# A change to a kernel

A Trainium2 kernel in Tile. Each change is traced through the code before it is run; then its result is given, and at the end why.

## The inputs

From the reference program:

~~~python
D_MODEL = 1024
BATCH = 1
SEQ = 256
DEPTH = 2
GRID_W = 64
N_MIXERS = 2
NA_HEADS = 16
NA_HEAD_DIM = D_MODEL // NA_HEADS
NA_KH = 8
NA_KW = 16
DA_HEADS = 8
DA_HEAD_DIM = D_MODEL // (2 * DA_HEADS)
Q_BLOCK = 128
T5_BUCKETS = 32
T5_MAX_DIST = 128
D_FF = 2816
CONV_WIDTH = 3
PLE_DIM = 256
N_NORMS = 5
N_A_LAYERS = (DEPTH + 1) // 2
N_B_LAYERS = DEPTH // 2
EPS = 1e-6
DEPTH_2 = 1
HG_HEADS = 4
HG_KDIM = 128
HG_VDIM = 128
HG_FDIM = HG_HEADS * HG_KDIM
HG_WIDTH = HG_HEADS * HG_VDIM
CHUNK = 64
MLA_HEADS = 4
Q_LORA = 256
KV_LORA = 128
NOPE_DIM = 128
ROPE_DIM = 64
V_DIM = 128
QK_DIM = NOPE_DIM + ROPE_DIM
MLA_WIDTH = MLA_HEADS * V_DIM
QBLOCK = 128
ROPE_THETA = 10000.0
MIX_WIDTH = HG_WIDTH + MLA_WIDTH
IN_SIZES = (HG_FDIM, HG_FDIM, HG_WIDTH, HG_WIDTH, Q_LORA, KV_LORA, ROPE_DIM)
IN_WIDTH = sum(IN_SIZES)
_drawn_inputs = setup_inputs
def setup_inputs(seed=0):
    out = dict(first_inputs(seed))
    for name, value in second_inputs(seed + 1).items():
        if name != "x":
            out[name + "_2"] = value
    return out
def setup_inputs(seed=0):
    import zlib
    import numpy as np
    out = dict(_drawn_inputs(seed))
    spreads = {}
    factors = {'ffn_conv_b': 3.507,
     'ln_ffn1_2': 8.0,
     'ln_mix_2': 6.291,
     'hg_out_norm_2': 26.36,
     'q_a_norm_2': 8.0,
     'kv_a_norm_2': 24.4,
     'ln_ffn2_2': 27.742,
     'ln_ple_2': 64.0,
     'ln_final_2': 8.238,
     'p_2': 3.441,
     'w_ple_gate_2': 5.162,
     'w_ple_proj_2': 3.444}
    for name, (base, spread) in spreads.items():
        noise = np.random.default_rng([zlib.crc32(name.encode()), seed]).standard_normal(out[name].shape)
        drawn = base * np.exp(spread * noise) if base else spread * noise
        out[name] = __import__('jax').numpy.asarray(drawn.astype(out[name].dtype))
    for name, factor in factors.items():
        out[name] = (out[name] * factor).astype(out[name].dtype)
    return out
~~~

## The kernel

This version passes the check below. Parts that the changes do not touch are left out, as marked.

~~~python
import math
from contextlib import ExitStack
import numpy as np
import concourse.bass as bass
import concourse.tile as tile
from concourse import mybir
from concourse._compat import with_exitstack
F32 = mybir.dt.float32
F32R = mybir.dt.float32r
I32 = mybir.dt.int32
U32 = mybir.dt.uint32
AF = mybir.ActivationFunctionType
# ... lines 13 to 18 stand in the diff
NF = F // 128
EPS = 1e-6
NEG = -1e30
LAMBDA_INIT = 0.8 - 0.6 * math.exp(-0.3)
LEVELS = (64, 32, 16, 8, 4, 2, 1)
COLS = {}
# ... lines 25 to 33 left out
NCOL = _col_layout()
# ... lines 35 to 37 left out
def _t5_bucket_onehot():
    rel = np.arange(-(S - 1), S)
    half, me = 16, 8
# ... lines 41 to 50 left out
def _consts():
    c = np.zeros((128, NCONST), np.float32)
    c[:, C_ID:C_ID + 128] = np.eye(128, dtype=np.float32)
    for ty, (c0, w0) in enumerate(((0, 0), (16, 8), (48, 32))):
        m = np.full((128, 32, 4), NEG, np.float32)
        for p in range(128):
            col = c0 + (p % 64) // 4
            st = min(max(col - 8, 0), 48)
# ... lines 59 to 71 left out
def _mchunks(w, kper=2):
# ... lines 73 to 78 left out
def prep(inp):
# ... lines 80 to 82 left out
    pt = np.concatenate([g["p"], g["p_2"]], 0).reshape(3, S, 2, 128)
# ... lines 84 to 91 left out
    cols = np.zeros((128, NCOL), np.float32)
    def put(name, a):
        cols[:, COLS[name]:COLS[name] + a.shape[1]] = a
# ... lines 95 to 126 left out
    hd, fr = i // 32, i % 32
    qcols = np.concatenate([192 * h + i for h in range(4)] + [192 * hd + 128 + fr, 192 * hd + 160 + fr])
    o["qup"] = _mchunks(g["w_q_up_2"][0][:, qcols])
    kcols = np.concatenate([256 * h + i for h in range(4)] + [256 * h + 128 + i for h in range(4)])
# ... lines 131 to 140 stand in the diff
    xtp = ctx.enter_context(tc.tile_pool(name="xtp", bufs=1))
    big = ctx.enter_context(tc.tile_pool(name="big", bufs=1))
    wraw = ctx.enter_context(tc.tile_pool(name="wraw", bufs=2))
    wsp = ctx.enter_context(tc.tile_pool(name="wsp", bufs=NS))
    wk = ctx.enter_context(tc.tile_pool(name="wk", bufs=1))
    sm = ctx.enter_context(tc.tile_pool(name="sm", bufs=4))
    ps = ctx.enter_context(tc.tile_pool(name="ps", bufs=2, space=PSUM))
    dram = ctx.enter_context(tc.tile_pool(name="dram", bufs=1, space=bass.MemoryType.DRAM))
# ... lines 149 to 195 stand in the diff
            n = A[name].shape[2]
            for i in range(nsub):
                subs.append((len(chunks), i, n // nsub, i == nsub - 1))
            chunks.append(A[name][r])
    def wdma():
# ... lines 201 to 214 stand in the diff
        W["next"] += 1
        lows.append((lo[:, :m], src, f32(hi)[:, :m], last))
    def prep_lo():
        lo, src, hi, last = lows.pop(0)
# ... lines 219 to 231 stand in the diff
        while W["next"] <= i:
            prep()
        while len(lows) > W["next"] - 1 - i:
# ... lines 235 to 241 stand in the diff
    def split_g(hi, lo, src, g):
        act.activation(hi, src, AF.Copy, scale=g)
        dve.scalar_tensor_tensor(lo, src, g, f32(hi), ALU.mult, ALU.subtract)
# ... lines 245 to 250 left out
    class Rows(list):
        def __init__(self, *a):
# ... lines 253 to 261 stand in the diff
            self.korder = korder or list(range(len(lhs)))
            self.kper = len(lhs) // nsub
            self.nb = (width + 511) // 512
            self.acc = [None, None]
            self.got = {}
            self.n = [0, 0]
        def mm(self, c, h):
            if isinstance(self.lhs, Rows):
                self.lhs.wait(h)
# ... lines 271 to 291 stand in the diff
            if self.n[h] == nk:
                add(self.epi(h, self.acc[h]))
# ... lines 294 to 309 left out
    def s_chunk(p, xt):
        xt.wait(0, 1)
        for b in range(2):
            w = take()
            for k in range(8):
# ... lines 315 to 321 stand in the diff
        rs = sm.tile([128, 8], F32, tag="rs", name="rs")
        dve.tensor_scalar(ms[:, :n], ss, 1.0 / dim, EPS, ALU.mult, ALU.add)
# ... lines 324 to 334 left out
        act.activation(junk, src, AF.Square, scale=RD, accum_out=ss[:, n:n + 1])
# ... lines 336 to 346 left out
    def norm_T(h, ss, gi, xt, perm=False):
        rs = rstd2(ss)
        dg = w1([128, 128], "dg")
# ... lines 350 to 373 stand in the diff
        for n in range(2):
# ... lines 375 to 380 stand in the diff
        ss = sm.tile([128, 2], F32, tag="ss", name="ss")
        for n in range(2):
            sl = slice(512 * n, 512 * n + 512)
            dve.scalar_tensor_tensor(x[:, h, sl], mg[:, sl], rs, x[:, h, sl], ALU.mult, ALU.add)
            sq_half(ss, n, x[:, h, sl])
        yield
        yield from norm_T(h, ss, gi, xt)
    def epi_add(h, acc, scale, gi, xt):
        ss = sm.tile([128, 2], F32, tag="ss", name="ss")
        for n in range(2):
# ... lines 391 to 406 stand in the diff
    def ffn_in(i, xt):
        G = [p for n in range(NF // 2) for p in slot_xt([n])]
        ready = [None] * NF
        def epi(j, p):
            gt, val = p[:, :S], p[:, S:]
            ga = w1([128, S], "ga")
            if i < 2:
                cw, cb = COLS[f"conv_w{i}"] + j, COLS[f"conv_b{i}"] + j
                taps = [cols[:, cw + NF * t:cw + NF * t + 1] for t in range(3)]
                cv = w1([128, S], "cv")
                act.activation(cv, gt, AF.Identity, scale=taps[1], bias=cols[:, cb:cb + 1])
                dve.scalar_tensor_tensor(cv[:, 1:], gt[:, :S - 1], taps[0], cv[:, 1:], ALU.mult, ALU.add)
                dve.scalar_tensor_tensor(cv[:, :S - 1], gt[:, 1:], taps[2], cv[:, :S - 1], ALU.mult, ALU.add)
                yield
                act.activation(ga, cv, AF.Gelu_apprx_tanh)
# ... lines 422 to 432 stand in the diff
        return ready
    def ple_load(i):
        pt = w2([128, 512], "pt")
        pool.dma_start(out=pt, in_=A["pT"][i])
        ph = wk.tile([128, 512], F32R, tag="pth", name="pth", bufs=1)
        pl = wk.tile([128, 512], F32R, tag="ptl", name="ptl", bufs=1)
        split(ph, pl, pt)
        r = Rows((ph[:, S * k:S * k + S], pl[:, S * k:S * k + S]) for k in range(2))
        r.half = [True, True]
        return r
    def ple_proj(lhs):
        pp = [slot(11 + h, [128, D], name="pp") for h in range(2)]
# ... lines 445 to 450 stand in the diff
    def softmax_max(src, bias, n, sc=1.0):
        mx = sm.tile([128, 1], F32, tag="mx", name="mx", bufs=8)
        t = w1([128, S], "sct")
        dve.tensor_tensor_reduce(
            out=t[:, :n], in0=src, in1=bias, op0=ALU.add, op1=ALU.max, scale=1.0, scalar=-3.0e38, accum_out=mx
# ... lines 456 to 459 left out
    def softmax_exp(e, t, nm, n, rsum, sc=1.0):
        act.activation(e, t[:, :n], AF.Exp, bias=nm, scale=sc, accum_out=rsum)
    def na_load():
        raw = [w4([128, 4, 141], "rpbraw") for _ in range(2)]
        mk = w2([128, 384], "namask")
        pool.dma_start(out=mk, in_=A["consts"][:, C_NA:C_NA + 384])
        rp = A["rpbF"]
        for g in range(2):
            for hh in range(2):
                for pr in range(4):
                    src = bass.AP(
                        tensor=rp.tensor, offset=rp.offset + (8 * g + 2 * pr + hh) * 465 + 108,
                        ap=[[1, 16], [31, 4], [1, 141]],
                    )
                    pool.dma_start(out=raw[g][64 * hh:64 * hh + 64, pr, :], in_=src)
        return raw, mk
    def na_bias(raw, mk, bm):
        for pr in range(8):
            for ty in range(3):
                v = raw[pr // 4][:, pr % 4, :]
                rv = bass.AP(tensor=v.tensor, offset=v.offset + 124 + 8 * ty, ap=[list(v.ap[0]), [-1, 32], [-31, 4]])
                dve.tensor_tensor(
                    bm[ty][:, pr, :].rearrange("p (j i) -> p j i", i=4), rv,
                    mk[:, 128 * ty:128 * ty + 128].rearrange("p (j i) -> p j i", i=4), ALU.add,
                )
            yield
    def v_stage(xt, after=None):
        V = [slot(4 + h, [128, D], name=f"v{h}") for h in range(2)]
# ... lines 488 to 493 stand in the diff
        MStage(xt, D, 8, epi).run(lead=8)
        return V
    def qk_evac(p):
# ... lines 497 to 502 stand in the diff
        V2 = slot(7, [128, D], name="v3")
# ... lines 504 to 508 left out
        V = v_stage(xt)
# ... lines 510 to 518 stand in the diff
                    pe.matmul(
                        sc[r, 128 * c:128 * c + 128], qk[r, 64 * c:64 * c + 64], qk[r, S + k0:S + k0 + 128],
# ... lines 521 to 523 left out
            e = w2([128, 512], "e0")
            rsum = sm.tile([128, 4], F32, tag="rsum4", name="rsum4")
# ... lines 526 to 546 stand in the diff
                    pe.matmul(
                        ov[64 * hh:64 * hh + 64, 64 * c:64 * c + 64], vs[vw][:, d0:d0 + 64],
                        pts[:, 128 * c + 64 * hh:128 * c + 64 * hh + 64], start=True, stop=True,
# ... lines 550 to 562 stand in the diff
        tb = sm.tile([32, 8], F32, tag="t5", name="t5", bufs=1)
# ... lines 564 to 574 stand in the diff
            raw = w4([128, 2, 384], "t5raw")
            pool.dma_start(
# ... lines 577 to 589 stand in the diff
        sv = sm.tile([128, 2], F32, tag="lams", name="lams", bufs=1)
        dve.tensor_reduce(sv, pr, AX.X, ALU.add)
        yield
        act.activation(sv, sv, AF.Exp)
        yield
        dve.tensor_tensor(nl, sv[:, 1:2], sv[:, 0:1], ALU.subtract)
        dve.tensor_scalar(nl, nl, -LAMBDA_INIT, None, ALU.add)
        dve.tensor_scalar(sgl, cols[:, COLS["subln"]:COLS["subln"] + 1], 1.0 - LAMBDA_INIT, None, ALU.mult)
    def layer1_attn(xt):
        bt = [slot(6 + n, [128, 2, 384], name="t5b") for n in range(4)]
        add(t5_bias(bt))
        V = v_stage(xt)
# ... lines 602 to 608 stand in the diff
            yield
            rsum = sm.tile([128, 2], F32, tag="rsum2", name="rsum2")
            o0 = 128 - 128 * qb
            es = []
            for m in range(2):
                e = w1([128, S], "e1")
# ... lines 615 to 620 stand in the diff
            dve.tensor_tensor(rr[:, 1:2], rr[:, 1:2], nl, ALU.mult)
# ... lines 622 to 628 stand in the diff
            pts = w1([128, S], "pts")
            act.activation(pts, pt[:, :S], AF.Copy)
            yield
            o = pt[:, 256:384]
# ... lines 633 to 642 left out
            on = w1([128, 128], "on")
            dve.tensor_scalar(on, o, rs[:, 0:1], None, ALU.mult)
            yield
# ... lines 646 to 664 stand in the diff
        dve.tensor_scalar(ang, ang, cst[:, C_FX:C_FX + 1], None, ALU.mult)
        magic = 12582912.0
        dve.tensor_scalar(n, ang, 1.0 / (2.0 * math.pi), magic, ALU.mult, ALU.add)
        dve.tensor_scalar(n, n, magic, None, ALU.subtract)
        c1 = 6.28125
        c2 = float(np.float32(np.round((2 * math.pi - c1) * 2.0 ** 20) / 2.0 ** 20))
        c3 = 2 * math.pi - c1 - c2
        for c in (c1, c2, c3):
            dve.scalar_tensor_tensor(ang, n, -c, ang, ALU.mult, ALU.add)
        lim = 3.1415925
        dve.tensor_scalar(ang, ang, lim, -lim, ALU.min, ALU.max)
        yield
        act.activation(cs[:, 1, :], ang, AF.Sin)
        dve.tensor_scalar(n, ang, -1.0, None, ALU.mult)
        dve.tensor_tensor(n, n, ang, ALU.max)
        dve.tensor_scalar(n, n, -1.0, math.pi / 2, ALU.mult, ALU.add)
        yield
        act.activation(cs[:, 0, :], n, AF.Sin)
    def lower_bound():
        c0 = COLS["lb"]
        mx = sm.tile([128, 4], F32, tag="lbm", name="lbm", bufs=1)
        t = sm.tile([128, 8], F32, tag="lbe", name="lbe", bufs=1)
        dve.tensor_tensor(mx, cols[:, c0:c0 + 4], cols[:, c0 + 4:c0 + 8], ALU.max)
        for r in range(2):
            dve.tensor_tensor(t[:, 4 * r:4 * r + 4], cols[:, c0 + 4 * r:c0 + 4 * r + 4], mx, ALU.subtract)
        act.activation(t, t, AF.Exp)
        yield
        dve.tensor_tensor(mx, t[:, 0:4], t[:, 4:8], ALU.add)
        dve.reciprocal(mx, mx)
        dve.tensor_tensor(lb[:, 0:4], t[:, 0:4], mx, ALU.mult)
        dve.tensor_scalar(lb[:, 4:8], lb[:, 0:4], -1.0, 1.0, ALU.mult, ALU.add)
# ... lines 696 to 705 left out
    def mixer(xt):
# ... lines 707 to 716 left out
        QN = slot(5, [128, 4, S], name="qn")
        qa = slot(6, [128, 4, S], name="qr")
        QR, AX_ = qa[:, 0:2, :], qa[:, 2:4, :].rearrange("p a (b t) -> p (a b) t", b=2)
        KN = slot(7, [128, 4, S], name="kn")
        MV = slot(8, [128, 2, 512], name="mv")
        AT = slot(9, [128, 8, 128], name="at")
        pool.memset(AT, 0.0)
        ct = [slot(11, [128, 3, S], F32R, "cth"), slot(12, [128, 3, S], F32R, "ctl")]
        cT = [(ct[0][:, k, :], ct[1][:, k, :]) for k in range(3)]
        krt = slot(14, [128, 2, S], name="krt")
        ready = [None] * 8
        cq = w4([128, 2, 448], "cq")
        st = dict(c=0, v=0, ct=None)
        def epi_c(h, acc):
            act.activation(cq[:, h, :], acc[0][:, :448], AF.Copy)
            ss = sm.tile([128, 2], F32, tag="ss", name="ss")
# ... lines 733 to 738 stand in the diff
            dve.tensor_scalar(cq[:, h, 0:256], cq[:, h, 0:256], rs[:, 0:1], None, ALU.mult)
            dve.tensor_scalar(cq[:, h, 256:384], cq[:, h, 256:384], rs[:, 1:2], None, ALU.mult)
            krs = w1([128, 256], "krs")
            for t in range(2):
                dve.tensor_copy(
                    krs[:, 128 * t:128 * t + 128].rearrange("p (a b) -> p a b", a=4),
# ... lines 745 to 751 stand in the diff
            for t in range(2):
                pe.transpose(pk[:, 128 * t:128 * t + 128], krs[:, 128 * t:128 * t + 128], ident)
            for k in range(3):
                c0 = COLS["qan"] + k
# ... lines 756 to 761 stand in the diff
                t1, t2 = w1([128, S], "kr"), w1([128, S], "kr")
                rope_apply(t1, t2, krt[:, 0, :], krt[:, 1, :])
                yield
                dve.tensor_copy(krt[:, 0, :], t1)
                dve.tensor_copy(krt[:, 1, :], t2)
# ... lines 767 to 775 stand in the diff
        for h in range(2):
            for m in (mc, mv):
# ... lines 778 to 796 stand in the diff
                    mm3(p[:, S * j:S * j + S], part(w[k], slice(None), sl), cT[k], k == 0, k == 1)
# ... lines 798 to 800 left out
            if b < 4:
# ... lines 802 to 829 stand in the diff
        flat = lambda t: t.rearrange("p a t -> p (a t)")
        for hd in range(4):
            act.activation(B[:, hd, :], B[:, hd, :], AF.Ln, scale=lb[:, 4 + hd:5 + hd], bias=lb[:, hd:hd + 1])
            dve.tensor_tensor_scan(B[:, hd, :], ones, B[:, hd, :], 0.0, ALU.mult, ALU.add)
        yield
        NL = len(LEVELS)
        Es = {}
        def exps(hs):
            E = w4([128, 4 * S], "lvl")
            nb = 4 * S // (2 * hs)
# ... lines 840 to 845 left out
            return E
        def fold(E, hs):
            vw = lambda t: t.rearrange("p (n two h) -> p n two h", two=2, h=hs)
            ev = vw(E)
            dve.tensor_tensor(ev[:, :, 1, :], ev[:, :, 1, :], vw(flat(HQ))[:, :, 1, :], ALU.mult)
# ... lines 851 to 857 stand in the diff
                    if E is not None:
                        a, b = E[:, o0:o0 + 128], E[:, o0:o0 + 128]
                    else:
                        a = HK[:, hd, 128 * h:128 * h + 128]
                        b = HQ[:, hd, 128 * h:128 * h + 128]
# ... lines 863 to 868 stand in the diff
        for n, hs in enumerate(sizes):
            nxt = exps(sizes[n + 1]) if n + 1 < len(sizes) else None
            yield
# ... lines 872 to 889 stand in the diff
                o = ov[h][:, 128 * hd:128 * hd + 128]
                pe.matmul(o, AT[:, 2 * hd + h, :], HV[:, h, 128 * hd:128 * hd + 128], start=True, stop=h == 0)
                if h:
                    pe.matmul(o, AX_[:, hd, :], HV[:, 0, 128 * hd:128 * hd + 128], start=False, stop=True)
# ... lines 894 to 900 stand in the diff
            for hd in range(4):
# ... lines 902 to 914 stand in the diff
        scale = float(192 ** -0.5)
# ... lines 916 to 922 stand in the diff
        pe.matmul(sc, QR[ro, 1, ql], krt[ro, 1, :nk], start=False, stop=True, tile_position=(32 * hd, 0))
        yield
        cm = cst[:, C_CM + 128 - 128 * qb:C_CM + 256]
        st, nm = softmax_max(sc, cm, nk, scale)
        e = w1([128, S], "e1")
        rsum = sm.tile([128, 1], F32, tag="rsum1", name="rsum1")
        softmax_exp(e[:, :nk], st, nm, nk, rsum, scale)
        yield
        rr = sm.tile([128, 1], F32, tag="rr1", name="rr1")
        dve.reciprocal(rr, rsum)
        dve.tensor_scalar(e[:, :nk], e[:, :nk], rr, None, ALU.mult)
        yield
        for kb in range(qb + 1):
            pe.transpose(t[:, 256 + 128 * kb:384 + 128 * kb], e[:, 128 * kb:128 * kb + 128], ident)
        pts = w1([128, S], "pts")
        act.activation(pts[:, :nk], t[:, 256:256 + nk], AF.Copy)
        yield
        for kb in range(qb + 1):
# ... lines 941 to 946 stand in the diff
# ... lines 947 to 949 left out
        plan(f"pp{i}")
# ... lines 951 to 968 left out
    cols = const.tile([128, NCOL], F32, name="cols")
# ... lines 970 to 977 left out
    sp.dma_start(out=x[:, 0, :], in_=A["x"][:, 0, :])
# ... lines 979 to 983 left out
    def first(h, xt):
# ... lines 985 to 988 left out
# ... lines 989 to 1006 stand in the diff
        xt = new_xt()
        pl = ple_load(i)
        MStage(lhs, D, 8, lambda h, acc: epi_post(h, acc, gp, 5 * i + 2, xt)).run(skew=3)
        pp = ple_proj(pl)
# ... lines 1011 to 1021 stand in the diff
        MStage(G, D, 22, lambda h, acc: epi_post(h, acc, gp, 5 * i + 4, xt2)).run(skew=6)
        dump(f"xf{i}", x)
        xt = new_xt()
        def after(h, ss, gi=5 * (i + 1), xt=xt):
            yield from norm_T(h, ss, gi, xt)
        MStage(xt2, D, 8, lambda h, acc: epi_gate(h, acc, pp, after)).run(lead=8)
        if i == 1:
            drain()
        dump(f"xp{i}", x)
    G = ffn_in(2, xt)
    xt = new_xt()
    MStage(G, D, 22, lambda h, acc: epi_add(h, acc, 0.5, 11, xt)).run(skew=6)
    dump("xb1", x)
    lhs = mixer(xt)
    xt = new_xt()
    pl = ple_load(2)
    MStage(lhs, D, 8, lambda h, acc: epi_add(h, acc, 1.0, 12, xt), [4, 5, 6, 7, 0, 1, 2, 3]).run(skew=3)
    pp = ple_proj(pl)
    drain()
# ... lines 1041 to 1046 left out
    def after(h, ss):
        rs = rstd2(ss)
        yield
        for n in range(2):
            sl = slice(512 * n, 512 * n + 512)
# ... lines 1052 to 1055 left out
    drain()
# ... lines 1057 to 1074 left out
~~~

## The check

Each version is built for the chip and then run in the instruction-level simulator with its race detector on. The run must end, and the outputs must be finite and agree with the reference within bounds. A version can fail by a data race, a semaphore race, a deadlock, NaN or inf, wrong values, a read of memory that it has not written, or a refusal by the build. The simulator fills memory that was never written with NaN and refuses most reads of bytes that still belong to an earlier tile. Tile gives a tile its slot at its first write; tiles of one tag take their slots in the order in which the code first writes them, while other ready work may be reordered; a deadlock over slots is found when the kernel is built.

## Change 1, to the kernel above

~~~diff
--- before.py
+++ after.py
@@ -13,6 +13,7 @@
 ALU = mybir.AluOpType
 AX = mybir.AxisListType
 PSUM = bass.MemoryType.PSUM
+SBUF = bass.MemoryType.SB
 S = 256
 D = 1024
 F = 2816
@@ -131,10 +132,99 @@
     o["kvup"] = _mchunks(g["w_kv_up_2"][0][:, kcols], 1)
     o["wo2"] = _mchunks(np.concatenate([g["w_out_2"][0][512:], g["w_out_2"][0][:512]], 0))
     return {k: np.ascontiguousarray(v) for k, v in o.items()}
+class Model:
+    LAT = 0.08
+    def __init__(self):
+        self.clk = dict(PE=0.0, ACT=0.0, DVE=0.0, POOL=0.0, SP=0.0, DMA=0.0)
+        self.seen, self.slots, self.born = {}, {}, {}
+        self.fin = 0.0
+    def tile(self, pool, bufs, shape, dt, tag, name):
+        t = pool.tile(shape, dt, tag=tag, name=name, bufs=bufs)
+        live = self.slots.setdefault((id(pool), tag), [])
+        live.append(t.tensor.name)
+        if len(live) > bufs:
+            old = live.pop(0)
+            self.born[t.tensor.name] = max(
+                [self.born.get(old, 0.0)] + [v[k] for v in self.seen.get(old, {}).values() for k in ("w", "r")]
+            )
+        return t
+    @staticmethod
+    def key(ap):
+        row = ap.ap[0][0]
+        lo = ap.offset % row
+        return ap.tensor.name, (lo, lo + 1 + sum(abs(s) * (n - 1) for s, n in list(ap.ap)[1:] if s > 0))
+    def op(self, eng, dur, outs, ins, lag=0.0):
+        t = self.clk[eng]
+        for aps, kinds in ((ins, ("w",)), (outs, ("w", "r"))):
+            for ap in aps:
+                name, (lo, hi) = self.key(ap)
+                t = max(t, self.born.get(name, 0.0))
+                whole = ap.space == PSUM
+                for (a, b), v in self.seen.get(name, {}).items():
+                    if whole or (a < hi and lo < b):
+                        for k in ("w", "r") if whole else kinds:
+                            t = max(t, v[k] + (self.LAT if v["e" + k] != eng else 0.0))
+        fin = t + dur
+        if lag:
+            self.clk[eng] = self.clk[eng] + 0.06
+        else:
+            self.clk[eng] = fin
+        for aps, k in ((ins, "r"), (outs, "w")):
+            for ap in aps:
+                name, r = self.key(ap)
+                v = self.seen.setdefault(name, {}).setdefault(r, dict(w=0.0, r=0.0, ew=eng, er=eng))
+                if fin + lag > v[k]:
+                    v[k], v["e" + k] = fin + lag, eng if not lag else "DMA"
+        self.fin = max(self.fin, fin + lag)
+class Engine:
+    def __init__(self, eng, key, model):
+        self.eng, self.k, self.m = eng, key, model
+    def __getattr__(self, name):
+        f = getattr(self.eng, name)
+        def call(*a, **kw):
+            r = f(*a, **kw)
+            outs = [kw[k] for k in ("out", "accum_out") if isinstance(kw.get(k), bass.AP)]
+            rest = list(a)
+            if "out" not in kw:
+                outs.insert(0, rest.pop(0))
+            ins = [v for v in rest if isinstance(v, bass.AP)]
+            ins += [v for k, v in kw.items() if k not in ("out", "accum_out") and isinstance(v, bass.AP)]
+            self.m.op(self.k, *self.cost(name, outs, [i for i in ins if i.space in (PSUM, SBUF)], kw))
+            return r
+        return call
+    def cost(self, name, outs, ins, kw):
+        free = lambda ap: math.prod(ap.shape[1:])
+        n = max(free(ap) for ap in outs + ins)
+        ps = any(ap.space == PSUM for ap in outs + ins)
+        if name == "dma_start":
+            outs_ = [o for o in outs if o.space == SBUF]
+            start = max(self.m.clk["DMA"], self.m.clk[self.k])
+            self.m.clk["DMA"] = start + outs[0].shape[0] * n * 4 / 330e3
+            return 0.06 if self.k != "POOL" else 1.0, outs_, ins, 2.0 + self.m.clk["DMA"] - self.m.clk[self.k]
+        if self.k == "PE":
+            n = free(ins[1])
+            dur = n / 2400 * (1 if ins[1].dtype == F32R and n >= 256 else 4) + 0.003
+        elif self.k == "ACT":
+            small = sum(1 for ap in ins if free(ap) == 1 and n > 1) + (len(outs) > 1)
+            dur = ((61 if ps else 112) + n) / 1200 + 0.093 * small
+        elif self.k == "DVE":
+            rate = 1.0
+            if name == "reciprocal":
+                rate = 8.0
+            elif name == "tensor_tensor_scan":
+                rate = 2.0
+            elif name in ("tensor_scalar", "tensor_copy") and not ps:
+                rate = 0.5
+            dur = (66 + n * rate) / 960
+        else:
+            dur = 0.464 if name == "tensor_tensor" else 0.1 + n * 1e-3
+        return dur, outs, ins
 @with_exitstack
 def body(ctx: ExitStack, tc: tile.TileContext, A: dict, out: bass.AP, dbg=None):
     nc = tc.nc
-    pe, act, dve, pool, sp = nc.tensor, nc.scalar, nc.vector, nc.gpsimd, nc.sync
+    M = Model()
+    pe, act, dve = Engine(nc.tensor, "PE", M), Engine(nc.scalar, "ACT", M), Engine(nc.vector, "DVE", M)
+    pool, sp = Engine(nc.gpsimd, "POOL", M), Engine(nc.sync, "SP", M)
     NS = 8
     const = ctx.enter_context(tc.tile_pool(name="const", bufs=1))
     res = ctx.enter_context(tc.tile_pool(name="res", bufs=1))
@@ -149,47 +239,74 @@
     ctx.enter_context(tc.manual_schedule())
     def dump(name, ap):
         if dbg is not None and name in dbg:
-            while fg:
-                q()
+            drain()
             pool.dma_start(out=dbg[name], in_=ap)
     def f32(ap):
         return ap.bitcast(F32)
-    def psa():
-        return ps.tile([128, 512], F32, tag="a", name="psa", bufs=4)
-    def pss():
-        return ps.tile([128, 512], F32, tag="s", name="pss", bufs=2)
-    def pst():
-        return ps.tile([128, 512], F32, tag="t", name="pst", bufs=2)
+    banks = dict(a=[0.0] * 4, s=[0.0] * 2, t=[0.0] * 2)
+    def bank(tag):
+        return M.tile(ps, len(bank0[tag]), [128, 512], F32, tag, f"ps{tag}")
+    bank0 = {k: tuple(v) for k, v in banks.items()}
+    def can(tag, n=1):
+        free = sorted(banks[tag])
+        return len(free) >= n and free[n - 1] <= M.clk["PE"] + SLACK
+    def claim(tag):
+        banks[tag].remove(min(banks[tag]))
+        return bank(tag)
+    def get(*tags):
+        while not all(can(t, tags.count(t)) for t in tags):
+            yield 0.5
+        return [claim(t) for t in tags]
+    def get_now(*tags):
+        until(lambda: all(len(banks[t]) >= tags.count(t) for t in tags))
+        return [claim(t) for t in tags]
+    def put(*tags):
+        for t in tags:
+            banks[t].append(M.fin)
     def slot(n, shape, dt=F32, name="g"):
-        return big.tile(shape, dt, tag=f"g{n}", name=name)
+        return M.tile(big, 1, shape, dt, f"g{n}", name)
     def w4(shape, name, dt=F32):
-        return wk.tile(shape, dt, tag="w4", name=name, bufs=3)
+        return M.tile(wk, 3, shape, dt, "w4", name)
     def w2(shape, name, dt=F32):
-        return wk.tile(shape, dt, tag="w2", name=name, bufs=4)
+        return M.tile(wk, 4, shape, dt, "w2", name)
     def w1(shape, name, dt=F32):
-        return wk.tile(shape, dt, tag="w1", name=name, bufs=8)
+        return M.tile(wk, 8, shape, dt, "w1", name)
     def gain_bc(i):
         t = wk.tile([128, D], F32, tag="gbc", name="gbc", bufs=1)
         pool.dma_start(out=t, in_=A["gains"][i:i + 1, :].broadcast_to([128, D]))
         return t
     fg = []
-    def add(gen, wait=1):
-        fg.append([gen, wait])
-    def q(n=1):
-        for _ in range(n):
+    SLACK = 0.3
+    def add(gen):
+        fg.append([gen, M.clk["PE"]])
+    def step(f):
+        M.fin = 0.0
+        try:
+            w = next(f[0])
+        except StopIteration:
+            fg.remove(f)
+            return
+        f[1] = max(M.fin, M.clk["PE"] + w if w else 0.0)
+    def q():
+        moved = True
+        while moved:
+            moved = False
             for f in list(fg):
-                f[1] -= 1
-                if f[1] <= 0:
-                    try:
-                        f[1] = next(f[0]) or 1
-                    except StopIteration:
-                        fg.remove(f)
-            wtick()
-    def drain(gens=None):
-        while fg:
-            q()
+                if f[1] <= M.clk["PE"] + SLACK:
+                    step(f)
+                    moved = True
+        fill(M.clk["PE"] + SLACK)
+    def until(cond):
+        while not cond():
+            assert fg
+            f = min(fg, key=lambda f: f[1])
+            M.clk["PE"] = max(M.clk["PE"], f[1])
+            fill(f[1])
+            step(f)
+    def drain():
+        until(lambda: not fg)
     chunks, subs = [], []
-    W = dict(next=0, use=0, freed=0, pend=0, dma=0)
+    W = dict(next=0, use=0, freed=0, dma=0)
     raws, parts, lows = {}, {}, []
     def plan(name, rows=None, nsub=2):
         for r in range(A[name].shape[0]) if rows is None else rows:
@@ -201,14 +318,14 @@
         r = W["dma"]
         if r < len(chunks):
             n = chunks[r].shape[-1]
-            raws[r] = wraw.tile([128, 2048], F32, tag="raw", name="raw")
+            raws[r] = M.tile(wraw, 2, [128, 2048], F32, "raw", "raw")
             sp.dma_start(out=raws[r][:, :n], in_=chunks[r])
             W["dma"] += 1
     def prep():
         i = W["next"]
         r, k, m, last = subs[i]
-        hi = wsp.tile([128, 1024], F32R, tag="hi", name="hi")
-        lo = wsp.tile([128, 1024], F32R, tag="lo", name="lo")
+        hi = M.tile(wsp, NS, [128, 1024], F32R, "hi", "hi")
+        lo = M.tile(wsp, NS, [128, 1024], F32R, "lo", "lo")
         src = raws[r][:, m * k:m * k + m]
         act.activation(hi[:, :m], src, AF.Copy)
         parts[i] = (hi[:, :m], lo[:, :m])
@@ -219,13 +336,14 @@
         dve.tensor_tensor(lo, src, hi, ALU.subtract)
         if last:
             wdma()
-    def wtick():
-        if lows:
-            prep_lo()
-        if W["next"] < len(subs) and W["next"] - W["freed"] < NS:
-            prep()
-        W["freed"] += W["pend"]
-        W["pend"] = 0
+    def fill(t):
+        while True:
+            if lows and M.clk["DVE"] <= t:
+                prep_lo()
+            elif W["next"] < len(subs) and W["next"] - W["freed"] < NS and len(lows) < 2 and M.clk["ACT"] <= t:
+                prep()
+            else:
+                return
     def take():
         i = W["use"]
         W["use"] += 1
@@ -235,7 +353,7 @@
             prep_lo()
         return parts.pop(i)
     def done():
-        W["pend"] += 1
+        W["freed"] += 1
     def split(hi, lo, src):
         act.activation(hi, src, AF.Copy)
         dve.tensor_tensor(lo, src, f32(hi), ALU.subtract)
@@ -253,9 +371,7 @@
             super().__init__(*a)
             self.half = [False, False]
         def wait(self, *halves):
-            while not all(self.half[h] for h in halves):
-                assert fg
-                q()
+            until(lambda: all(self.half[h] for h in halves))
     class MStage:
         def __init__(self, lhs, width, nsub, epilogue, korder=None):
             self.lhs, self.w, self.nsub, self.epi = lhs, width, nsub, epilogue
@@ -271,21 +387,21 @@
             if c not in self.got:
                 self.got[c] = [take(), 0]
             if self.acc[h] is None:
-                self.acc[h] = [psa() for _ in range(self.nb)]
+                self.acc[h] = get_now(*["a"] * self.nb)
             (hi, lo), _ = self.got[c]
             bw = self.w // self.nb
             nk = len(self.lhs)
             for kk in range(self.kper):
                 k = self.korder[c * self.kper + kk]
-                while self.lhs[k] is None or (callable(self.lhs[k]) and self.lhs[k](h) is None):
-                    assert fg
-                    q()
+                until(lambda: self.lhs[k] is not None and not (callable(self.lhs[k]) and self.lhs[k](h) is None))
                 l = self.lhs[k](h) if callable(self.lhs[k]) else self.lhs[k]
                 st = part(l, slice(None), slice(128 * h, 128 * h + 128))
                 self.n[h] += 1
                 for n in range(self.nb):
                     sl = slice(kk * self.w + n * bw, kk * self.w + (n + 1) * bw)
                     mm3(self.acc[h][n][:, :bw], st, (hi[:, sl], lo[:, sl]), self.n[h] == 1, self.n[h] == nk)
+                    if n + 1 < self.nb or kk + 1 < self.kper:
+                        q()
             self.got[c][1] += 1
             if self.got[c][1] == 2:
                 done()
@@ -315,7 +431,7 @@
                 mm3(p[:, S * b:S * b + S], part(w, slice(None), slice(128 * k, 128 * k + 128)), xt[k], k == 0, k == 7)
                 if k == 7:
                     done()
-                if k % 4 == 3 and not (b == 1 and k == 7):
+                if k % 2 == 1 and not (b == 1 and k == 7):
                     q()
     def rstd(ss, n, dim):
         ms = sm.tile([128, 8], F32, tag="ms", name="ms")
@@ -350,24 +466,27 @@
         dve.tensor_scalar(dg, ident, rs[:, 0:1], None, ALU.mult)
         yield
         c0 = COLS["gain"] + 8 * gi
-        for b in range(2):
-            p = pss() if b == 0 else pst()
-            for j in range(4):
-                k = 4 * b + j
-                pe.matmul(p[:, 128 * j:128 * j + 128], x[:, h, 128 * k:128 * k + 128], dg, start=True, stop=True)
-            for j in range(4):
-                k = 4 * b + j
-                hi, lo = xt[k]
-                src = p[:, 128 * j:128 * j + 128]
-                if perm:
-                    src = src.rearrange("p (r c) -> p r c", r=2)
-                    hi = hi.rearrange("p (c r) -> p r c", r=4)[:, 2 * h:2 * h + 2, :]
-                    lo = lo.rearrange("p (c r) -> p r c", r=4)[:, 2 * h:2 * h + 2, :]
-                else:
-                    hi = hi[:, 128 * h:128 * h + 128]
-                    lo = lo[:, 128 * h:128 * h + 128]
-                split_g(hi, lo, src, cols[:, c0 + k:c0 + k + 1])
+        p = yield from get("s", "t")
+        for k in range(8):
+            o = p[k % 2][:, 128 * (k // 2):128 * (k // 2) + 128]
+            pe.matmul(o, x[:, h, 128 * k:128 * k + 128], dg, start=True, stop=True)
+        for k in range(8):
+            hi, lo = xt[k]
+            src = p[k % 2][:, 128 * (k // 2):128 * (k // 2) + 128]
+            if perm:
+                src = src.rearrange("p (r c) -> p r c", r=2)
+                hi = hi.rearrange("p (c r) -> p r c", r=4)[:, 2 * h:2 * h + 2, :]
+                lo = lo.rearrange("p (c r) -> p r c", r=4)[:, 2 * h:2 * h + 2, :]
+            else:
+                hi = hi[:, 128 * h:128 * h + 128]
+                lo = lo[:, 128 * h:128 * h + 128]
+            split_g(hi, lo, src, cols[:, c0 + k:c0 + k + 1])
+        put("s", "t")
         xt.half[h] = True
+        if perm and h == 0:
+            xt.half[0] = None
+        elif perm:
+            xt.half[0] = True
     def epi_post(h, acc, gp, gi, xt):
         ss = sm.tile([128, 2], F32, tag="ss", name="ss")
         mg = w4([128, D], "mg")
@@ -375,6 +494,7 @@
             sl = slice(512 * n, 512 * n + 512)
             sq_half(ss, n, acc[n])
             dve.tensor_tensor(mg[:, sl], acc[n], gp[:, sl], ALU.mult)
+        put("a", "a")
         yield
         rs = rstd2(ss)
         yield
@@ -391,16 +511,19 @@
             sl = slice(512 * n, 512 * n + 512)
             dve.scalar_tensor_tensor(x[:, h, sl], acc[n], scale, x[:, h, sl], ALU.mult, ALU.add)
             sq_half(ss, n, x[:, h, sl])
+        put("a", "a")
         yield
         yield from norm_T(h, ss, gi, xt)
     def epi_gate(h, acc, pp, after):
         ss = sm.tile([128, 2], F32, tag="ss", name="ss")
+        sg = [w2([128, 512], "sg") for _ in range(2)]
+        for n in range(2):
+            act.activation(sg[n], acc[n], AF.Sigmoid)
+        put("a", "a")
         for n in range(2):
             sl = slice(512 * n, 512 * n + 512)
-            sg = w2([128, 512], "sg")
-            act.activation(sg, acc[n], AF.Sigmoid)
-            dve.tensor_tensor(sg, sg, pp[h][:, sl], ALU.mult)
-            dve.tensor_tensor(x[:, h, sl], x[:, h, sl], sg, ALU.add)
+            dve.tensor_tensor(sg[n], sg[n], pp[h][:, sl], ALU.mult)
+            dve.tensor_tensor(x[:, h, sl], x[:, h, sl], sg[n], ALU.add)
             sq_half(ss, n, x[:, h, sl])
         yield
         yield from after(h, ss)
@@ -422,11 +545,12 @@
             else:
                 act.activation(ga, gt, AF.Silu)
             dve.tensor_tensor(ga, ga, val, ALU.mult)
+            put("st"[j % 2])
             yield
             split(G[j][0], G[j][1], ga)
             ready[j] = G[j]
         for j in range(NF):
-            p = pss() if j % 2 else pst()
+            p, = get_now("st"[j % 2])
             s_chunk(p, xt)
             add(epi(j, p))
             q()
@@ -445,6 +569,7 @@
         def epi(h, acc):
             for n in range(2):
                 act.activation(pp[h][:, 512 * n:512 * n + 512], acc[n], AF.Copy)
+            put("a", "a")
             yield
         MStage(lhs, D, 2, epi).run()
         return pp
@@ -488,6 +613,7 @@
         def epi(h, acc):
             for n in range(2):
                 act.activation(V[h][:, 512 * n:512 * n + 512], acc[n], AF.Copy)
+            put("a", "a")
             if h and after:
                 after()
             yield
@@ -497,6 +623,7 @@
         qk = w2([128, 512], "qk")
         dve.tensor_scalar(qk[:, :S], p[:, :S], 0.125, None, ALU.mult)
         act.activation(qk[:, S:], p[:, S:], AF.Copy)
+        put("a")
         return qk
     def layer0_attn(xt, bm):
         V1 = slot(6, [128, D], name="v2")
@@ -510,9 +637,11 @@
         oT = slot_xt(range(4))
         ready = [None] * 8
         win = [(0, 0, 0), (32, 2, 1), (96, 3, 1), (128, 1, 2)]
-        def pair(pr, qk):
+        def pair(pr, p):
             vs = [V[0], V[1], V1, V2]
-            sc = pss()
+            qk = qk_evac(p)
+            yield
+            sc, = yield from get("s")
             for c, (k0, _, _) in enumerate(win):
                 for hh in range(2):
                     r = slice(64 * hh, 64 * hh + 64)
@@ -526,21 +655,23 @@
             for c, (_, _, ty) in enumerate(win):
                 t, nm = softmax_max(sc[:, 128 * c:128 * c + 128], bm[ty][:, pr, :], 128)
                 softmax_exp(e[:, 128 * c:128 * c + 128], t, nm, 128, rsum[:, c:c + 1])
-            yield 2
+            put("s")
+            yield
             rr = sm.tile([128, 4], F32, tag="rr4", name="rr4")
             dve.reciprocal(rr, rsum)
             for c in range(4):
                 sl = slice(128 * c, 128 * c + 128)
                 dve.tensor_scalar(e[:, sl], e[:, sl], rr[:, c:c + 1], None, ALU.mult)
             yield
-            pt = pst()
+            pt, = yield from get("t")
             for c in range(4):
                 sl = slice(128 * c, 128 * c + 128)
                 pe.transpose(pt[:, sl], e[:, sl], ident)
             pts = w2([128, 512], "pts")
             act.activation(pts, pt, AF.Copy)
-            yield
-            ov = pst()
+            put("t")
+            yield
+            ov, = yield from get("t")
             for c, (_, vw, _) in enumerate(win):
                 for hh in range(2):
                     d0 = 128 * pr + 64 * hh
@@ -550,13 +681,14 @@
                     )
             hi, lo = (t.rearrange("p (r c) -> p r c", r=4) for t in oT[pr])
             split(hi, lo, ov[:, :S].rearrange("p (c r) -> p r c", r=4))
+            put("t")
             ready[pr] = oT[pr]
         for pr in range(8):
-            p = psa()
+            p, = get_now("a")
             s_chunk(p, xt)
             if pr == 0:
                 shift()
-            add(pair(pr, qk_evac(p)), 2)
+            add(pair(pr, p))
             q()
         return ready
     def t5_table():
@@ -564,11 +696,12 @@
         oh = w2([32, 512], "oh")
         pool.dma_start(out=tb, in_=A["t5"])
         pool.dma_start(out=oh, in_=A["oh"])
-        yield 8
-        p = psa()
+        yield 10.0
+        p, = yield from get("a")
         pe.matmul(p[:8, :], tb, oh, start=True, stop=True)
         rev = w2([8, 512], "rev")
         dve.tensor_copy(rev, p[:8, :])
+        put("a")
         pool.dma_start(out=t5scr, in_=rev)
     def t5_bias(bt):
         for n in range(4):
@@ -577,13 +710,13 @@
                 out=raw,
                 in_=bass.AP(tensor=t5scr.tensor, offset=t5scr.offset + 1024 * n, ap=[[1, 128], [512, 2], [1, 384]]),
             )
-            yield 3
+            yield
             rv = bass.AP(tensor=raw.tensor, offset=raw.offset + 383, ap=[list(raw.ap[0]), [384, 2], [-1, 384]])
             dve.tensor_copy(bt[n], rv)
     def lam_full():
         lt = w1([128, 256], "lam")
         pool.dma_start(out=lt, in_=A["lam"].broadcast_to([128, 256]))
-        yield 4
+        yield 6.0
         pr = w1([128, 2, 64], "lamp")
         lv = lt.rearrange("p (a b d) -> p a b d", a=2, b=2)
         dve.tensor_tensor(pr, lv[:, :, 0, :], lv[:, :, 1, :], ALU.mult)
@@ -602,7 +735,7 @@
         oT = slot_xt(range(4))
         ready = [[None, None] for _ in range(8)]
         def unit(hd, qb, qk):
-            sc = [pss(), pss()]
+            sc = yield from get("s", "s")
             for m in range(2):
                 r = slice(64 * m, 64 * m + 64)
                 pe.matmul(sc[m][:, :S], qk[r, 128 * qb:128 * qb + 128], qk[r, S:], start=True, stop=True)
@@ -615,6 +748,7 @@
                 t, nm = softmax_max(sc[m][:, :S], bt[hd // 2][:, hd % 2, o0:o0 + S], S)
                 softmax_exp(e, t, nm, S, rsum[:, m:m + 1])
                 es.append(e)
+            put("s", "s")
             yield
             rr = sm.tile([128, 2], F32, tag="rr2", name="rr2")
             dve.reciprocal(rr, rsum)
@@ -622,7 +756,7 @@
             dve.tensor_scalar(es[1], es[1], rr[:, 1:2], None, ALU.mult)
             dve.scalar_tensor_tensor(es[0], es[0], rr[:, 0:1], es[1], ALU.mult, ALU.add)
             yield
-            pt = pst()
+            pt, = yield from get("t")
             for kb in range(2):
                 sl = slice(128 * kb, 128 * kb + 128)
                 pe.transpose(pt[:, sl], es[0][:, sl], ident)
@@ -646,19 +780,24 @@
             pe.transpose(pt[:, 384:], on, ident)
             sl = slice(128 * qb, 128 * qb + 128)
             split_g(oT[hd][0][:, sl], oT[hd][1][:, sl], pt[:, 384:], sgl)
+            put("t")
             ready[hd][qb] = oT[hd]
+        def head(hd, p):
+            qk = qk_evac(p)
+            yield
+            add(unit(hd, 0, qk))
+            yield 2.0
+            add(unit(hd, 1, qk))
         for hd in range(8):
-            p = psa()
+            p, = get_now("a")
             s_chunk(p, xt)
-            qk = qk_evac(p)
-            add(unit(hd, 0, qk), 2)
-            add(unit(hd, 1, qk), 4)
+            add(head(hd, p))
             q()
         return [(lambda h, r=r: r[h]) for r in ready]
     def rope_tables():
         pi = w1([128, S], "posi", I32)
         pool.dma_start(out=pi, in_=A["pos"].broadcast_to([128, S]))
-        yield 4
+        yield 6.0
         ang = w1([128, S], "ang")
         n = w1([128, S], "angn")
         dve.tensor_copy(ang, pi)
@@ -733,6 +872,7 @@
             junk = w1([128, 256], "junk1")
             act.activation(junk, acc[0][:, :256], AF.Square, scale=1.0 / 16, accum_out=ss[:, 0:1])
             act.activation(junk[:, :128], acc[0][:, 256:384], AF.Square, scale=128 ** -0.5, accum_out=ss[:, 1:2])
+            put("a")
             yield
             rs = rstd(ss, 2, 1)
             yield
@@ -745,7 +885,7 @@
                     cq[:, h, 384 + 32 * t:416 + 32 * t].unsqueeze(1).broadcast_to([128, 4, 32]),
                 )
             yield
-            pq, pk = pss(), pst()
+            pq, pk = yield from get("s", "t")
             hs = slice(128 * h, 128 * h + 128)
             for k in range(3):
                 pe.transpose(pq[:, 128 * k:128 * k + 128], cq[:, h, 128 * k:128 * k + 128], ident)
@@ -756,6 +896,7 @@
                 split_g(cT[k][0][:, hs], cT[k][1][:, hs], pq[:, 128 * k:128 * k + 128], cols[:, c0:c0 + 1])
             for t in range(2):
                 act.activation(krt[:, t, hs], pk[:, 128 * t:128 * t + 128], AF.Copy)
+            put("s", "t")
             st["c"] += 1
             if st["c"] == 2:
                 yield
@@ -767,9 +908,11 @@
                 st["ct"] = True
         def epi_v(h, acc):
             act.activation(HV[:, h, :], acc[0], AF.Copy)
+            put("a")
             yield
         def epi_g(h, acc):
             act.activation(HG[:, h, :], acc[0], AF.Silu)
+            put("a")
             st["g"] = st.get("g", 0) + 1
             yield
         mc, mv = MStage(xt, 448, 4, epi_c), MStage(xt, 512, 4, epi_v)
@@ -778,19 +921,19 @@
                 for c in range(4):
                     m.mm(c, h)
         for hd in range(4):
-            p = psa()
+            p, = get_now("a")
             s_chunk(p, xt)
             act.activation(HQ[:, hd, :], p[:, :S], AF.Copy)
             act.activation(B[:, hd, :], p[:, S:], AF.Sigmoid)
             act.activation(HK[:, hd, :], p[:, S:], AF.Sigmoid, scale=-1.0)
+            put("a")
             dve.tensor_scalar(HK[:, hd, :], HK[:, hd, :], lb[:, 4 + hd:5 + hd], None, ALU.mult)
             q()
         add(hgrn(HQ, HK, B, HV, HG, AT, AX_, ones, masks, ready, st))
-        while st["ct"] is None:
-            q()
+        until(lambda: st["ct"] is not None)
         w = [take(), take()]
         for b in (4, 0, 2):
-            p = psa()
+            p, = get_now("a")
             for j in range(2):
                 for k in range(2):
                     sl = slice(128 * (b + j), 128 * (b + j) + 128)
@@ -802,28 +945,31 @@
                 act.activation(QN[:, b:b + 2, :].rearrange("p a t -> p (a t)"), p, AF.Copy)
             else:
                 rope_apply(QR[:, 0, :], QR[:, 1, :], p[:, :S], p[:, S:])
+            put("a")
             q()
         w = take()
         for b in range(0, 4, 2):
-            p = psa()
+            p, = get_now("a")
             for j in range(2):
                 mm3(p[:, S * j:S * j + S], part(w, slice(None), slice(128 * (b + j), 128 * (b + j) + 128)), cT[2],
                     True, True)
             act.activation(KN[:, b:b + 2, :].rearrange("p a t -> p (a t)"), p, AF.Copy)
+            put("a")
             q()
         for h in range(2):
-            p = psa()
+            p, = get_now("a")
             mm3(p, part(cT[2], slice(None), slice(128 * h, 128 * h + 128)), part(w, slice(None), slice(512, 1024)),
                 True, True)
             if h:
                 done()
             act.activation(MV[:, h, :], p, AF.Copy)
+            put("a")
             q()
         oTm = slot_xt([10, 13])
         mready = [[None, None] for _ in range(4)]
         for hd in range(4):
             for qb in range(2):
-                add(mla(hd, qb, QN, QR, KN, MV, krt, oTm, mready), 1 + 2 * (2 * hd + qb))
+                add(mla(hd, qb, QN, QR, KN, MV, krt, oTm, mready))
         MStage(xt, 512, 4, epi_g).run()
         return [(lambda h, k=k: ready[k]) for k in range(4)] + [(lambda h, r=r: r[h]) for r in mready]
     def hgrn(HQ, HK, B, HV, HG, AT, AX_, ones, masks, ready, st):
@@ -851,7 +997,7 @@
             dve.tensor_tensor(ev[:, :, 0, :], ev[:, :, 0, :], vw(flat(HK))[:, :, 0, :], ALU.mult)
         def scores(E, li):
             for g in range(2):
-                p = pss()
+                p, = yield from get("s")
                 for j in range(4):
                     hd, h = (4 * g + j) // 2, j % 2
                     o0 = S * hd + 128 * h
@@ -863,6 +1009,7 @@
                     pe.matmul(p[:, 128 * j:128 * j + 128], a, b, start=True, stop=True)
                 mk = masks[:, li:li + 1, :].broadcast_to([128, 4, 128])
                 dve.copy_predicated(AT[:, 4 * g:4 * g + 4, :], mk, p.rearrange("p (a t) -> p a t", a=4))
+                put("s")
         sizes = (128,) + LEVELS
         E = exps(sizes[0])
         yield
@@ -872,18 +1019,19 @@
             fold(E, hs)
             yield
             if n == 0:
-                p = pss()
+                p, = yield from get("s")
                 for hd in range(4):
                     pe.matmul(p[:, 128 * hd:128 * hd + 128], E[:, S * hd:S * hd + 128],
                               E[:, S * hd + 128:S * hd + 256], start=True, stop=True)
                 act.activation(flat(AX_), p, AF.Copy)
+                put("s")
             else:
-                scores(E, n - 1)
+                yield from scores(E, n - 1)
             yield
             E = nxt
-        scores(None, NL)
-        yield
-        ov = [pss() for _ in range(2)]
+        yield from scores(None, NL)
+        yield
+        ov = yield from get("s", "s")
         ss = sm.tile([128, 8], F32, tag="ss8", name="ss8")
         for h in range(2):
             for hd in range(4):
@@ -894,7 +1042,7 @@
                 junk = w1([128, 128], "junk1")
                 act.activation(junk, o, AF.Square, accum_out=ss[:, 4 * h + hd:4 * h + hd + 1])
         while st.get("g", 0) < 2:
-            yield
+            yield 1.0
         rs = rstd(ss, 8, 128)
         yield
         for h in range(2):
@@ -902,13 +1050,15 @@
                 sl = slice(128 * hd, 128 * hd + 128)
                 dve.scalar_tensor_tensor(HG[:, h, sl], ov[h][:, sl], rs[:, 4 * h + hd:4 * h + hd + 1], HG[:, h, sl],
                                          ALU.mult, ALU.mult)
+        put("s", "s")
         oT = slot_xt([0, 1])
         for hd in range(4):
-            p = pss()
+            p, = yield from get("s")
             for h in range(2):
                 pe.transpose(p[:, 128 * h:128 * h + 128], HG[:, h, 128 * hd:128 * hd + 128], ident)
             g = cols[:, COLS["hgn"] + hd:COLS["hgn"] + hd + 1]
             split_g(oT[hd][0], oT[hd][1], p[:, :S], g)
+            put("s")
             ready[hd] = oT[hd]
             yield
     def mla(hd, qb, QN, QR, KN, MV, krt, oT, ready):
@@ -916,7 +1066,7 @@
         ro = slice(32 * hd, 32 * hd + 32)
         nk = 128 * (qb + 1)
         ql = slice(128 * qb, 128 * qb + 128)
-        t = pst()
+        t, = yield from get("t")
         sc = t[:, :nk]
         pe.matmul(sc, QN[:, hd, ql], KN[:, hd, :nk], start=True, stop=False)
         pe.matmul(sc, QR[ro, 0, ql], krt[ro, 0, :nk], start=False, stop=False, tile_position=(32 * hd, 0))
@@ -941,6 +1091,7 @@
             pe.matmul(t[:, 0:128], MV[:, kb, 128 * hd:128 * hd + 128], pts[:, 128 * kb:128 * kb + 128],
                       start=kb == 0, stop=kb == qb)
         split(oT[hd][0][:, ql], oT[hd][1][:, ql], t[:, 0:128])
+        put("t")
         ready[hd][qb] = oT[hd]
     for nm in ("na", "da"):
         i = 0 if nm == "na" else 1
@@ -989,18 +1140,10 @@
         yield from norm_T(h, ss, 0, xt, perm=True)
     xt = new_xt()
     f0, f1 = first(0, xt), first(1, xt)
-    next(f0)
-    next(f0)
-    prep()
-    for _ in f0:
-        pass
-    next(f1)
-    next(f1)
-    prep()
-    for _ in f1:
-        pass
+    add(f0)
+    add(f1)
     bm = [slot(8 + ty, [128, 8, 128], name="nabias") for ty in range(3)]
-    add(na_bias(*na_load(), bm), 12)
+    add(na_bias(*na_load(), bm))
     for i in range(2):
         lhs = layer0_attn(xt, bm) if i == 0 else layer1_attn(xt)
         gp = gain_bc(5 * i + 1)
@@ -1011,11 +1154,11 @@
         drain()
         dump(f"xa{i}", x)
         if i == 0:
-            add(t5_table(), 4)
-            add(lam_full(), 20)
+            add(t5_table())
+            add(lam_full())
         else:
-            add(rope_tables(), 4)
-            add(lower_bound(), 20)
+            add(rope_tables())
+            add(lower_bound())
         G = ffn_in(i, xt)
         gp = gain_bc(5 * i + 3)
         xt2 = slot_xt(range(4))
~~~

### Trace

**Step 1. Hunks in order.**
- `SBUF` constant, used only by the cost code.
- `Model` and `Engine`: wrappers that forward each call and keep an estimated clock; every emitted instruction goes through them.
- `psa/pss/pst` become `get`, `get_now` and `put` over `banks` (a 4, s 2, t 2), same tags and shapes.
- `slot`, `w4`, `w2`, `w1` go through `M.tile` with bufs 1, 3, 4, 8.
- `add`, `q`, `until`, `drain`: generators ordered by modelled time.
- `fill` replaces `wtick`; `done` frees at once.
- `MStage.mm` calls `q()` between products; `s_chunk` calls it every 2 k.
- `norm_T`: one s and one t bank, products alternate; `half` is handled for `perm`.
- Epilogues gain `put`; `epi_gate` takes two `sg`.
- `ffn_in`, `pair`, `unit`, `head`, `mixer`, `hgrn`, `mla` claim and return banks; delays change.
- Start-up: `f0`, `f1`, `na_bias` all queued.

**Step 2. Does the wrapper alter an instruction?** `r = f(*a, **kw)` passes the arguments unchanged. `rest = list(a)` is a copy, so the `pop(0)` touches nothing real. PE cost reads `ins[1]`: for `pe.matmul(o, lhsT, rhs, ...)` that is rhs, for `pe.transpose(o, src, ident)` it is ident. For a DMA to DRAM `outs_` is empty, while `outs[0].shape` still exists. `key` divides by the partition step, which is nonzero for on-chip operands. Code already uses `raw.tensor`, `raw.offset`, `raw.ap`, so `t.tensor.name` fits. No operand changes engine or memory.

**Step 3. Bank accounting.** Is each `put` after the last use, with the right count?
- Width D stages have nb = 2 and put "a","a": `epi_post`, `epi_add`, `epi_gate`, V and `ple_proj`. Widths 448 and 512 have nb = 1 and put one.
- `epi_post` reads `acc[n]` in the square and the product, then puts; later lines read only `mg`.
- `ffn_in`: j = 0 takes "s", j = 1 "t", j = 21 "t"; `put("st"[j % 2])` follows the product with `val`, the last read.
- `pair`: s is put after the four exps; t after the copy to `pts`; the second t after `split`.
- `unit`: both s after the exps; t after the last `split_g`.
- `mla`: t after `split`. `hgrn`: the two `ov` banks after the `HG` product.
All accesses of a returned bank are emitted before another claim can take it, so in emission order at most 4, 2 and 2 tiles are live.

**Step 4. Can holders wait on each other?** `norm_T` and `epi_c` claim s and t together and return them without a yield. `ffn_in` claims s before `xt.wait(0, 1)`: that leaves one s and two t, enough for each `norm_T` in turn. `hgrn` holds both s and loops `while st.get("g", 0) < 2: yield 1.0`. That needs `epi_g`, which uses only "a", and the main line runs that stage without s. `mla` needs only t. `t5_table` claims an "a" and returns it in one step. A stage may need 4 "a" banks; `get_now` runs the queued epilogues, which return theirs before any further claim. No circle appears.

**Step 5. Can `q` spin or `assert fg` fire?** A bare `yield` sets the time to `M.fin`, and the generator has moved on. The waiting loops yield 0.5 or 1.0, above `SLACK` 0.3, so the inner loop leaves them. In `until` the smallest time is stepped and the PE clock rises to it, so a poller cannot starve a later one for ever.

**Step 6. `half` with `perm`.** `f0` sets `half[0] = None` and `f1` sets both true. If `f1` finished first, `None` would stay and the assertion would fire. `f0` is first in the list, and `min` returns the first on a tie. Their steps run on the same in-order ACT and DVE clocks, so each `f0` time is at most the matching `f1` time. `f0` ends first. The printed lines of `first` are few, but its tail is `norm_T(h, ss, 0, xt, perm=True)` for both.

**Step 7. Weights.** Can `prep` find `raws[r]` missing? `wdma` runs in `prep_lo` on a last part. `fill` preps only with fewer than 2 lows pending, so even a one-part chunk has the chunk two back already issued. In `take`, `next == i` means nothing was prepped since the previous `take`, whose second loop left `lows` empty; one prep follows. For slots, `W["next"] - W["freed"] < NS` stops at 8, and `done()` comes after the last `mm3` of the part: in `mm` it follows the kk loop, and the new inner `q()` runs while the part still counts as held. The mixer pair `mc`, `mv` holds 4 + 4 = 8, which fits.

**Step 8. Interleaving inside a group.** The new `q()` can put other matmuls between two products of an accumulation. The Trainium skill's PSUM page says `first_mm` clears only the bank of its output. Other generators write different banks, and groups in one bank are emitted without a yield where they overlap, so no partial sum is cleared.

**Step 9. `xt2` over G.** `xt2` reuses g0..g3 while G is read. With nsub 22, c = k; skew 6 leaves h = 1 with k = 16..21 when h = 0 ends. G[0..7] are in g0..g3 and already read. `norm_T` starts after h = 0 only, so that survives earlier stepping.

**Step 10. Data emitted before its reader?**
- `bm`: `na_bias` emits row 0 at once and steps when DVE reaches it, about 0.6 us a row once the pool DMAs land. `pair(0)` follows the V stage (8 x 2 x 2 x 3 products of 0.21 us, about 20 us) and one chunk; `pair(pr)` reads only row pr.
- `t5scr`: written 10 us into an ffn of about 110 us; `t5_bias` comes afterwards.
- V: its epilogue is queued at the current clock and is stepped at the next `q()`, before the `pair` generators exist.
- `bt[3]` is first read at hd = 6, far later.
- `lam_full` and `rope_tables` hold a w1 tile for 6 us, in which ffn takes about 2 to 4 others out of 8.

**Step 11. Scratch tags with eight `mla` at once.** Each first runs `t, = yield from get("t")`, and only 2 can hold t; the w1 tiles come after that, so few are live. In `pair`, a waiting generator holds one w2 (`qk`, `e` or `pts`) and takes one more; pairs are about 9 us apart, so 2 or 3 overlap with 4 slots. `unit` holds one `e` (`es[0]`) across the t claim; heads are spaced by about 9 us, within 8. For w4, `cq` plus two `lvl` makes 3, and `cq` has been transposed before `st["ct"]`. The allocation of `ones` and `masks` is in omitted lines.

**Step 12. PSUM readers in `norm_T`.** ACT and DVE both read one bank. Since the bank trackers serialise engines on one bank and all eight products precede the reads, there is no collision.

**Step 13. Weighing.** No certain fault was met. The riskiest new access is the claim of scratch and banks in model order, above all the `None` in `half` and the w1/w2 occupancy; the first closes with `min(fg, key=lambda f: f[1])` and in-order clocks, the banks with `put` after the last use. What remains is a slot deadlock from timing drift or a wrapper call in omitted lines. The forecast is a pass, with deadlock the next candidate.

Verdict before the run: it passes the check (chance of passing: 80 in 100).

### Result

The version passed the check.

## Why change 1 passed

A near version read memory that it had not written, or went out of bounds:

~~~text
RuntimeError: Attempt to read data for sbuf tensor xh0_104 (id: 16) accessed memory that's partially uninitialized
~~~

From that version to this one:

~~~diff
--- before.py
+++ after.py
@@ -484,4 +484,8 @@
         put("s", "t")
         xt.half[h] = True
+        if perm and h == 0:
+            xt.half[0] = None
+        elif perm:
+            xt.half[0] = True
     def epi_post(h, acc, gp, gi, xt):
         ss = sm.tile([128, 2], F32, tag="ss", name="ss")
~~~

The place most likely to break is the first transposed input. With `perm`, half `h` writes `hi.rearrange("p (c r) -> p r c", r=4)[:, 2 * h:2 * h + 2, :]`. That is two of every four columns across all 256, so columns 0 to 127 are complete only after both halves.

`MStage.mm` waits with `self.lhs.wait(h)`, and for h = 0 it then reads `slice(128 * h, 128 * h + 128)`. The kernel before the change ran both generators to their end before any reader (`for _ in f0`, `for _ in f1`). The change queues them with `add(f0)` and `add(f1)`, so the flag alone now guards the read.

`xt.half[0] = None` keeps `until(lambda: all(self.half[h] for h in halves))` going after the first half. `xt.half[0] = True` in the `elif perm` branch releases it when the second half has been emitted.

The near version lacks exactly these four lines and stopped with `xh0_104` "partially uninitialized". That fits a half-0 read emitted while 64 of its 128 columns were unwritten. The message names the tensor but not the reader; the V stage is the likely one.

The rule that decides the case is Tile's: it tracks each instruction against the accesses emitted so far, so it orders a read only after writes already emitted. The message confirms the effect.

On a chip. No chip run of this version is shown, and a pass in the simulator leaves that open.

The trace in hindsight. The forecast was right. Step 6 found the deciding lines and the generator order that lets `half[0]` end true, and step 13 named the `None`, beside the w1/w2 occupancy, as the riskiest point. It never said what the `None` prevents: the column interleave under `perm`, and the half-0 reader in `MStage.mm`, were not traced. Step 10 asked about data emitted before its reader but left out this first `xt`. Step 6 rests partly on the left-out head of `first`, step 9 on the left-out `run`, and step 11 on estimated spacing. For this build, the pass settles the doubts about slot deadlock, the `assert fg` checks and calls in unseen lines.

To carry over. When producers that used to finish before their readers become queued generators, compare the columns each producer writes with the columns each ready flag promises, above all where a rearranged write spreads one half over the whole tile.
